# Engine choice for the small RMS-norm statistic adds in the two reciprocal-root helpers

A Trainium2 kernel in Tile, reviewed for correctness before it was run.

## The reference

~~~python
import math
import jax
import jax.numpy as jnp
from jax import lax
import numpy as np
D_MODEL = 1024
BATCH = 1
SEQ = 256
DEPTH = 2
MEM_LEN = 256
N_BRANCHES = 4
MIX_WIDTH = D_MODEL // N_BRANCHES
HEAD_DIM = 64
MIX_HEADS = MIX_WIDTH // HEAD_DIM
NSA_CMP_LEN = 32
NSA_CMP_STRIDE = 16
NSA_SLC_LEN = 64
NSA_TOP_N = 8
NSA_WINDOW = 512
Q_BLOCK = 128
FORCE_BONUS = 1e4
N_BUCKETS = 32
MAX_DISTANCE = 128
RET_CHUNK = 128
ROPE_BASE = 10000.0
RET_NORM_EPS = 1e-5
RWKV_DECAY_LORA = 32
RWKV_AAA_LORA = 32
RWKV_GATE_LORA = 64
RWKV_GN_EPS = 64e-5
RWKV_SIZES = (MIX_WIDTH, MIX_WIDTH, MIX_WIDTH, RWKV_DECAY_LORA, RWKV_AAA_LORA, RWKV_GATE_LORA)
RWKV_COLS = sum(RWKV_SIZES)
CONV_WIDTH = 3
XA_HEADS = 4
XA_HEAD_DIM = D_MODEL // XA_HEADS
D_FF = 4 * D_MODEL
IN_SIZES = (MIX_WIDTH, 6 * HEAD_DIM, 3 * MIX_HEADS, 4 * MIX_WIDTH, RWKV_COLS, 3 * MIX_WIDTH, N_BRANCHES * D_MODEL)
IN_COLS = sum(IN_SIZES)
RMS_EPS = 1e-6
NEG_INF = -1e30
kernel_name = 'hybrid_nsa_retention_rwkv7_shortconv_block'
def split_cols(z, sizes):
    return jnp.split(z, np.cumsum(sizes)[:-1].tolist(), axis=-1)
def rms_norm(x, g):
    xf = x.astype(jnp.float32)
    y = xf * lax.rsqrt(jnp.mean(xf * xf, axis=-1, keepdims=True) + RMS_EPS)
    return (y * g.astype(jnp.float32)).astype(x.dtype)
def head_norm(u, eps):
    mu = jnp.mean(u, axis=-1, keepdims=True)
    var = jnp.mean(jnp.square(u - mu), axis=-1, keepdims=True)
    return (u - mu) * lax.rsqrt(var + eps)
def t5_bucket(dist):
    n = jnp.maximum(dist, 0)
    max_exact = N_BUCKETS // 2
    nf = jnp.maximum(n, 1).astype(jnp.float32)
    large = max_exact + (jnp.log(nf / max_exact) / math.log(MAX_DISTANCE / max_exact)
                         * (N_BUCKETS - max_exact)).astype(jnp.int32)
    large = jnp.minimum(large, N_BUCKETS - 1)
    return jnp.where(n < max_exact, n, large)
def masked_softmax(s, valid):
    return jax.nn.softmax(jnp.where(valid, s, NEG_INF), axis=-1)
def nsa_mixer(q, kv, gate_logits, cmp_w, cmp_pe, rel_bias):
    B, S, H, Dh = q.shape
    dt = q.dtype
    f32 = jnp.float32
    scale = Dh ** -0.5
    k_c, v_c, k_s, v_s, k_w, v_w = jnp.split(kv, 6, axis=-1)
    n_cmp = (S - NSA_CMP_LEN) // NSA_CMP_STRIDE + 1
    cmp_start = jnp.arange(n_cmp) * NSA_CMP_STRIDE
    cmp_idx = cmp_start[:, None] + jnp.arange(NSA_CMP_LEN)[None, :]
    k_cmp = jnp.einsum('bnld,lde->bne', k_c[:, cmp_idx] + cmp_pe, cmp_w[0])
    v_cmp = jnp.einsum('bnld,lde->bne', v_c[:, cmp_idx] + cmp_pe, cmp_w[1])
    cmp_end = cmp_start + NSA_CMP_LEN - 1
    n_slc = S // NSA_SLC_LEN
    top_n = min(NSA_TOP_N, n_slc)
    slc_start = jnp.arange(n_slc) * NSA_SLC_LEN
    overlap = jnp.clip(jnp.minimum(cmp_start[:, None] + NSA_CMP_LEN, slc_start[None, :] + NSA_SLC_LEN)
                       - jnp.maximum(cmp_start[:, None], slc_start[None, :]), 0).astype(f32) / NSA_CMP_LEN
    k_blk = k_s.reshape(B, n_slc, NSA_SLC_LEN, Dh)
    v_blk = v_s.reshape(B, n_slc, NSA_SLC_LEN, Dh)
    b_idx = jnp.arange(B)[:, None, None]
    k_wp = jnp.pad(k_w, ((0, 0), (NSA_WINDOW, 0), (0, 0)))
    v_wp = jnp.pad(v_w, ((0, 0), (NSA_WINDOW, 0), (0, 0)))
    gates = jax.nn.sigmoid(gate_logits.astype(f32)).reshape(B, S, H, 3)
    n_qb = S // Q_BLOCK
    q_b = q.reshape(B, n_qb, Q_BLOCK, H, Dh).swapaxes(0, 1)
    g_b = gates.reshape(B, n_qb, Q_BLOCK, H, 3).swapaxes(0, 1)
    bias_f = rel_bias.astype(f32)
    def block_fn(args):
        qb, gb, bi = args
        t = bi * Q_BLOCK + jnp.arange(Q_BLOCK)
        d_c = t[:, None] - cmp_end[None, :]
        s_c = (jnp.einsum('bqhd,bnd->bhqn', qb, k_cmp).astype(f32) * scale
               + bias_f[t5_bucket(d_c)].transpose(2, 0, 1))
        p_c = masked_softmax(s_c, d_c >= 0) * (t >= NSA_CMP_LEN - 1)[:, None].astype(f32)
        o_c = jnp.einsum('bhqn,bnd->bqhd', p_c.astype(dt), v_cmp)
        imp = jnp.einsum('bhqn,nm->bqm', p_c, overlap)
        blk = jnp.arange(n_slc)
        cur = t // NSA_SLC_LEN
        forced = (blk[None, :] == 0) | (blk[None, :] == cur[:, None]) | (blk[None, :] == cur[:, None] - 1)
        imp = jnp.where(forced, imp + FORCE_BONUS, imp)
        imp = jnp.where(blk[None, :] <= cur[:, None], imp, NEG_INF)
        _, sel = lax.top_k(imp, top_n)
        k_g = k_blk[b_idx, sel].reshape(B, Q_BLOCK, top_n * NSA_SLC_LEN, Dh)
        v_g = v_blk[b_idx, sel].reshape(B, Q_BLOCK, top_n * NSA_SLC_LEN, Dh)
        pos_s = (sel[..., None] * NSA_SLC_LEN + jnp.arange(NSA_SLC_LEN)).reshape(B, Q_BLOCK, -1)
        d_s = t[None, :, None] - pos_s
        s_s = (jnp.einsum('bqhd,bqkd->bhqk', qb, k_g).astype(f32) * scale
               + bias_f[t5_bucket(d_s)].transpose(0, 3, 1, 2))
        p_s = masked_softmax(s_s, (d_s >= 0)[:, None])
        o_s = jnp.einsum('bhqk,bqkd->bqhd', p_s.astype(dt), v_g)
        k_wb = lax.dynamic_slice_in_dim(k_wp, bi * Q_BLOCK, NSA_WINDOW + Q_BLOCK, axis=1)
        v_wb = lax.dynamic_slice_in_dim(v_wp, bi * Q_BLOCK, NSA_WINDOW + Q_BLOCK, axis=1)
        pos_w = bi * Q_BLOCK - NSA_WINDOW + jnp.arange(NSA_WINDOW + Q_BLOCK)
        d_w = t[:, None] - pos_w[None, :]
        valid_w = (d_w >= 0) & (d_w < NSA_WINDOW) & (pos_w[None, :] >= 0)
        s_w = (jnp.einsum('bqhd,bkd->bhqk', qb, k_wb).astype(f32) * scale
               + bias_f[t5_bucket(d_w)].transpose(2, 0, 1))
        p_w = masked_softmax(s_w, valid_w)
        o_w = jnp.einsum('bhqk,bkd->bqhd', p_w.astype(dt), v_wb)
        out = gb[..., 0:1] * o_c + gb[..., 1:2] * o_s + gb[..., 2:3] * o_w
        return out.astype(dt)
    out = lax.map(block_fn, (q_b, g_b, jnp.arange(n_qb)))
    return out.swapaxes(0, 1).reshape(B, S, H * Dh)
def rotary(u, pos):
    half = u.shape[-1] // 2
    inv_freq = ROPE_BASE ** (-jnp.arange(half, dtype=jnp.float32) / half)
    ang = pos.astype(jnp.float32)[:, None] * inv_freq[None, :]
    cos = jnp.cos(ang)[None, :, None, :]
    sin = jnp.sin(ang)[None, :, None, :]
    u1, u2 = u[..., :half], u[..., half:]
    return jnp.concatenate([u1 * cos - u2 * sin, u2 * cos + u1 * sin], axis=-1)
def retention_mixer(q, k, v, g, norm_g):
    B, S, C = q.shape
    H = C // HEAD_DIM
    f32 = jnp.float32
    pos = jnp.arange(S)
    qh = rotary(q.reshape(B, S, H, HEAD_DIM).astype(f32), pos) * HEAD_DIM ** -0.5
    kh = rotary(k.reshape(B, S, H, HEAD_DIM).astype(f32), pos)
    vh = v.reshape(B, S, H, HEAD_DIM).astype(f32)
    L = min(RET_CHUNK, S)
    nc = S // L
    lg = jnp.log(1.0 - 2.0 ** (-5.0 - jnp.arange(H, dtype=f32)))
    n = jnp.arange(L, dtype=f32)
    diff = n[:, None] - n[None, :]
    inner_decay = jnp.where(diff >= 0, jnp.exp(jnp.maximum(diff, 0.0)[None] * lg[:, None, None]), 0.0)
    q_decay = jnp.exp((n + 1.0)[None, :] * lg[:, None])
    k_decay = jnp.exp((L - 1.0 - n)[None, :] * lg[:, None])
    chunk_decay = jnp.exp(L * lg)
    def to_chunks(u):
        return u.reshape(B, nc, L, H, HEAD_DIM).transpose(1, 0, 3, 2, 4)
    def step(state, inp):
        qc, kc, vc = inp
        att = jnp.einsum('bhld,bhmd->bhlm', qc, kc) * inner_decay
        o = (jnp.einsum('bhlm,bhmd->bhld', att, vc)
             + jnp.einsum('bhld,bhde->bhle', qc, state) * q_decay[None, :, :, None])
        state = (state * chunk_decay[None, :, None, None]
                 + jnp.einsum('bhmd,bhme->bhde', kc * k_decay[None, :, :, None], vc))
        return state, o
    state0 = jnp.zeros((B, H, HEAD_DIM, HEAD_DIM), f32)
    _, o = lax.scan(step, state0, (to_chunks(qh), to_chunks(kh), to_chunks(vh)))
    o = o.transpose(1, 0, 3, 2, 4).reshape(B, S, H, HEAD_DIM)
    o = head_norm(o, RET_NORM_EPS) * norm_g.astype(f32).reshape(H, HEAD_DIM)
    return (jax.nn.silu(g.astype(f32)) * o.reshape(B, S, C)).astype(q.dtype)
def rwkv7_mixer(z, mu, w0, w2, a0, a2, g2, k_k, k_a, r_k, ln_g, ln_b):
    B, S, _ = z.shape
    C = MIX_WIDTH
    H = C // HEAD_DIM
    N = HEAD_DIM
    dt = z.dtype
    f32 = jnp.float32
    zf = z.astype(f32)
    zf = zf + (jnp.pad(zf, ((0, 0), (1, 0), (0, 0)))[:, :-1] - zf) * mu
    r, k, v, wl, al, gl = split_cols(zf, RWKV_SIZES)
    w_log = -jax.nn.softplus(-(w0 + jnp.tanh(wl) @ w2)) - 0.5
    decay = jnp.exp(-jnp.exp(w_log))
    a = jax.nn.sigmoid(a0 + al @ a2)
    g = jax.nn.sigmoid(gl) @ g2
    kk = (k * k_k).reshape(B, S, H, N)
    kk = kk / jnp.maximum(jnp.sqrt(jnp.sum(kk * kk, axis=-1, keepdims=True)), 1e-12)
    k = k * (1.0 + (a - 1.0) * k_a)
    def heads(u):
        return u.reshape(B, S, H, N)
    rh, wh, kh, vh, ah = heads(r), heads(decay), heads(k), heads(v), heads(a)
    def seq_first(u):
        return u.transpose(1, 0, 2, 3)
    def step(state, inp):
        r_t, w_t, k_t, v_t, kk_t, a_t = inp
        sa = jnp.einsum('bhvk,bhk->bhv', state, -kk_t)
        state = (state * w_t[:, :, None, :]
                 + sa[..., None] * (kk_t * a_t)[:, :, None, :]
                 + v_t[..., None] * k_t[:, :, None, :])
        return state, jnp.einsum('bhvk,bhk->bhv', state, r_t)
    state0 = jnp.zeros((B, H, N, N), f32)
    xs = (seq_first(rh), seq_first(wh), seq_first(kh), seq_first(vh), seq_first(kk), seq_first(ah))
    _, y = lax.scan(step, state0, xs)
    y = y.transpose(1, 0, 2, 3)
    y = head_norm(y, RWKV_GN_EPS) * ln_g.astype(f32).reshape(H, N) + ln_b.astype(f32).reshape(H, N)
    y = y + jnp.sum(rh * kh * r_k.astype(f32).reshape(H, N), axis=-1, keepdims=True) * vh
    return (y.reshape(B, S, C) * g).astype(dt)
def short_conv_mixer(z, conv_w):
    b_g, c_g, xt = jnp.split(z, 3, axis=-1)
    u = c_g * xt
    C = u.shape[-1]
    y = lax.conv_general_dilated(u, conv_w[:, None, :].astype(u.dtype), window_strides=(1,),
                                 padding=[(CONV_WIDTH - 1, 0)],
                                 dimension_numbers=('NWC', 'WIO', 'NWC'),
                                 feature_group_count=C)
    return b_g * y
def cross_attention(h, m, wq, wkv, wo):
    B, S, D = h.shape
    M = m.shape[1]
    q = (h @ wq).reshape(B, S, XA_HEADS, XA_HEAD_DIM)
    k, v = jnp.split(m @ wkv, 2, axis=-1)
    k = k.reshape(B, M, XA_HEADS, XA_HEAD_DIM)
    v = v.reshape(B, M, XA_HEADS, XA_HEAD_DIM)
    s = jnp.einsum('bshd,bmhd->bhsm', q, k).astype(jnp.float32) * XA_HEAD_DIM ** -0.5
    p = jax.nn.softmax(s, axis=-1).astype(h.dtype)
    o = jnp.einsum('bhsm,bmhd->bshd', p, v).reshape(B, S, D)
    return o @ wo
def setup_inputs(seed: int = 0) -> dict:
    key = jax.random.key(seed)
    ks = iter(jax.random.split(key, 48))
    f32 = jnp.float32
    def nrm(shape, scale):
        return scale * jax.random.normal(next(ks), shape, f32)
    def gain(shape):
        return 1.0 + 0.02 * jax.random.normal(next(ks), shape, f32)
    def unif(shape, lo, hi):
        return jax.random.uniform(next(ks), shape, f32, lo, hi)
    return {
        'x': nrm((BATCH, SEQ, D_MODEL), 1.0),
        'mem': nrm((BATCH, MEM_LEN, D_MODEL), 1.0),
        'ln_mix_pre': gain((DEPTH, D_MODEL)),
        'w_in': nrm((DEPTH, D_MODEL, IN_COLS), D_MODEL ** -0.5),
        'nsa_cmp_w': nrm((DEPTH, 2, NSA_CMP_LEN, HEAD_DIM, HEAD_DIM), (NSA_CMP_LEN * HEAD_DIM) ** -0.5),
        'nsa_cmp_pe': nrm((DEPTH, NSA_CMP_LEN, HEAD_DIM), 0.02),
        'rel_bias': nrm((N_BUCKETS, MIX_HEADS), 0.5),
        'ret_norm_g': gain((DEPTH, MIX_WIDTH)),
        'rwkv_mu': unif((DEPTH, RWKV_COLS), 0.0, 1.0),
        'rwkv_w0': unif((DEPTH, MIX_WIDTH), -6.0, 1.0),
        'rwkv_w2': nrm((DEPTH, RWKV_DECAY_LORA, MIX_WIDTH), 0.1),
        'rwkv_a0': nrm((DEPTH, MIX_WIDTH), 0.1),
        'rwkv_a2': nrm((DEPTH, RWKV_AAA_LORA, MIX_WIDTH), 0.1),
        'rwkv_g2': nrm((DEPTH, RWKV_GATE_LORA, MIX_WIDTH), RWKV_GATE_LORA ** -0.5),
        'rwkv_k_k': 0.85 + 0.02 * jax.random.normal(next(ks), (DEPTH, MIX_WIDTH), f32),
        'rwkv_k_a': gain((DEPTH, MIX_WIDTH)),
        'rwkv_r_k': nrm((DEPTH, MIX_WIDTH), 0.1),
        'rwkv_ln_g': gain((DEPTH, MIX_WIDTH)),
        'rwkv_ln_b': nrm((DEPTH, MIX_WIDTH), 0.02),
        'conv_w': nrm((DEPTH, CONV_WIDTH, MIX_WIDTH), CONV_WIDTH ** -0.5),
        'w_branch': nrm((DEPTH, N_BRANCHES, MIX_WIDTH, D_MODEL), MIX_WIDTH ** -0.5),
        'w_mix_out': nrm((DEPTH, D_MODEL, D_MODEL), D_MODEL ** -0.5),
        'ln_mix_post': gain((DEPTH, D_MODEL)),
        'ln_xa_pre': gain((DEPTH, D_MODEL)),
        'ln_mem': gain((DEPTH, D_MODEL)),
        'xa_wq': nrm((DEPTH, D_MODEL, D_MODEL), D_MODEL ** -0.5),
        'xa_wkv': nrm((DEPTH, D_MODEL, 2 * D_MODEL), D_MODEL ** -0.5),
        'xa_wo': nrm((DEPTH, D_MODEL, D_MODEL), D_MODEL ** -0.5),
        'ln_xa_post': gain((DEPTH, D_MODEL)),
        'ln_mlp_pre': gain((DEPTH, D_MODEL)),
        'mlp_w1': nrm((DEPTH, D_MODEL, D_FF), D_MODEL ** -0.5),
        'mlp_w2': nrm((DEPTH, D_FF, D_MODEL), D_FF ** -0.5),
        'ln_mlp_post': gain((DEPTH, D_MODEL)),
    }
def reference(x, mem, ln_mix_pre, w_in, nsa_cmp_w, nsa_cmp_pe, rel_bias, ret_norm_g,
              rwkv_mu, rwkv_w0, rwkv_w2, rwkv_a0, rwkv_a2, rwkv_g2, rwkv_k_k, rwkv_k_a, rwkv_r_k,
              rwkv_ln_g, rwkv_ln_b, conv_w, w_branch, w_mix_out, ln_mix_post,
              ln_xa_pre, ln_mem, xa_wq, xa_wkv, xa_wo, ln_xa_post,
              ln_mlp_pre, mlp_w1, mlp_w2, ln_mlp_post):
    B, S, _ = x.shape
    for l in range(DEPTH):
        h = rms_norm(x, ln_mix_pre[l])
        z = h @ w_in[l]
        z_q, z_kv, z_g, z_ret, z_rwkv, z_conv, z_gate = split_cols(z, IN_SIZES)
        o_nsa = nsa_mixer(z_q.reshape(B, S, MIX_HEADS, HEAD_DIM), z_kv, z_g,
                          nsa_cmp_w[l], nsa_cmp_pe[l], rel_bias)
        r_q, r_k, r_v, r_g = jnp.split(z_ret, 4, axis=-1)
        o_ret = retention_mixer(r_q, r_k, r_v, r_g, ret_norm_g[l])
        o_rwkv = rwkv7_mixer(z_rwkv, rwkv_mu[l], rwkv_w0[l], rwkv_w2[l], rwkv_a0[l], rwkv_a2[l],
                             rwkv_g2[l], rwkv_k_k[l], rwkv_k_a[l], rwkv_r_k[l],
                             rwkv_ln_g[l], rwkv_ln_b[l])
        o_conv = short_conv_mixer(z_conv, conv_w[l])
        gates = jax.nn.sigmoid(z_gate).reshape(B, S, N_BRANCHES, D_MODEL)
        branches = (o_nsa, o_ret, o_rwkv, o_conv)
        merged = gates[:, :, 0] * (branches[0] @ w_branch[l, 0])
        for m in range(1, N_BRANCHES):
            merged = merged + gates[:, :, m] * (branches[m] @ w_branch[l, m])
        x = x + rms_norm(merged @ w_mix_out[l], ln_mix_post[l])
        h = rms_norm(x, ln_xa_pre[l])
        mn = rms_norm(mem, ln_mem[l])
        x = x + rms_norm(cross_attention(h, mn, xa_wq[l], xa_wkv[l], xa_wo[l]), ln_xa_post[l])
        h = rms_norm(x, ln_mlp_pre[l])
        x = x + rms_norm(jnp.square(jax.nn.relu(h @ mlp_w1[l])) @ mlp_w2[l], ln_mlp_post[l])
    return x
_drawn_inputs = setup_inputs
def setup_inputs(seed=0):
    import zlib
    import numpy as np
    out = dict(_drawn_inputs(seed))
    spreads = {}
    factors = {'nsa_cmp_pe': 6.53,
     'ret_norm_g': 6.147,
     'rwkv_w2': 3.752,
     'rwkv_a0': 3.23,
     'rwkv_k_k': 7.062,
     'rwkv_k_a': 5.346,
     'rwkv_ln_g': 7.007,
     'rwkv_ln_b': 7.231,
     'ln_mix_post': 2.776,
     'ln_xa_pre': 3.319,
     'ln_xa_post': 3.205,
     'ln_mlp_pre': 3.456,
     'ln_mlp_post': 3.692}
    for name, (base, spread) in spreads.items():
        noise = np.random.default_rng([zlib.crc32(name.encode()), seed]).standard_normal(out[name].shape)
        drawn = base * np.exp(spread * noise) if base else spread * noise
        out[name] = jnp.asarray(drawn.astype(out[name].dtype))
    for name, factor in factors.items():
        out[name] = (out[name] * factor).astype(out[name].dtype)
    return out
~~~

## The kernel before

This version passed the check below.

Parts that the change does not touch are left out, as marked.

~~~python
import math
from contextlib import contextmanager
import numpy as np
import concourse.bass as bass
import concourse.tile as tile
from concourse import mybir
from concourse.masks import make_identity
F32 = mybir.dt.float32
F32R = mybir.dt.float32r
BF16 = mybir.dt.bfloat16
AF = mybir.ActivationFunctionType
OP = mybir.AluOpType
AX = mybir.AxisListType
PSUM = bass.MemoryType.PSUM
DRAM = bass.MemoryType.DRAM
D = 1024
T = 256
DEPTH = 2
H = 4
UNIT = 1024
C = 64
RMS_EPS = 1e-6
NEG = -1e30
O_Q, O_KC, O_KS, O_VS, O_KW, O_VW, O_NG = 0, 256, 384, 448, 512, 576, 640
O_RQ, O_RK, O_RV, O_RG = 652, 908, 1164, 1420
O_RW, O_CV, O_Z = 1676, 2572, 3340
HALVES = (slice(0, 64), slice(64, 128))
# ... lines 28 to 31 left out
NT_CHUNKS = ((0, 3), (3, 3), (6, 2))
RWKV_ORDER = (6, 2, 3, 0, 1, 4, 5)
Z_ORDER = (3, 1, 0, 2)
WARM_UP = 18
# ... lines 36 to 106 left out
UNITS = unit_specs()
ORDER = unit_order()
USIZE = {k: u[2] * len(u[3]) for k, u in UNITS.items()}
PC = {}
# ... lines 111 to 114 left out
NPC = _n
ROWS = ["ln_mix_pre", "ln_mix_post", "ln_xa_pre", "ln_xa_post", "ln_mlp_pre", "ln_mlp_post"]
# ... lines 117 to 181 left out
CONSTS, COFF = build_consts()
LATER = ("dec", "ohr")
NCKEEP = COFF["dec"][0]
def body(nc, tc, wts, x, mem, memT, pc, rows, r256, cmpw, cmpe, relb, lora, cst, out, dbg=None):
    from contextlib import ExitStack
    with ExitStack() as ctx:
        sb = {n: ctx.enter_context(tc.tile_pool(name=n, bufs=1)) for n in STRETCH}
        ps = ctx.enter_context(tc.tile_pool(name="ps", bufs=4, space=PSUM))
        dr = ctx.enter_context(tc.tile_pool(name="dr", bufs=1, space=DRAM))
        ctx.enter_context(tc.manual_schedule())
        Prog(nc, tc, sb, ps, dr, wts, x, mem, memT, pc, rows, r256, cmpw, cmpe, relb, lora, cst, out, dbg).run()
NB = {"raw": 5, "hi": 8, "lo": 8, "g8": 7, "g4": 12, "g2": 13, "g1": 5, "s": 14, "x8": 6,
      "p1": 1, "tok1": 1, "tok2": 1, "lk": 1, "ng": 1}
NPS = {"A": 4, "B": 2, "C": 2, "S": 8}
POOL_OF = {"raw": "k4", "hi": "k4", "lo": "k4", "g4": "k4", "A": "bank", "B": "bank", "C": "bank", "S": "bank"}
NSLOT = {**NB, **NPS, "k4": 23, "bank": 8}
STRETCH = {"base": ("Gc", "der"), "k4": ("k4",), "g2": ("g2",), "step": ("tok10", "tok20", "x80"), "g8": ("g8",),
           "back": ("p10", "s2"), "g8s": ("g84", "g85", "g86"),
           "sb": ()}
HOME = {tag: s for s, tags in STRETCH.items() for tag in tags}
LEAD = 24
PIECES = ((0, 2), (2, 2), (4, 4))
KEEP = 1000.0
TICK = 10.24 / 3
WARM = 3060
LAT = {"PE": 0.2, "ACT": 0.2, "DVE": 0.2, "POOL": 0.2, "DMA": 2.5}
OWN = {"PE": 0.0, "ACT": 0.15, "DVE": 0.13, "POOL": 0.1, "DMA": 2.5}
# ... lines 209 to 507 left out
SPLIT_RANK = (-1, 2.5, 8, 10)
# ... lines 509 to 517 left out
class Prog:
# ... lines 519 to 542 left out
    def dve(self, cost, out, ins, emit):
        return self.s.add("DVE", cost, [out], ins, emit)
    def tt(self, out, a, b, op, pool=False):
        e = self.nc.gpsimd if pool else self.nc.vector
        f = lambda: e.tensor_tensor(real(out), real(a), real(b), op)
        if pool:
            return self.s.add("POOL", 0.15 + self.free(out) / 500, [out], [a, b], f)
        return self.dve(0.07 + self.free(out) / 960, out, [a, b], f)
    def stt(self, out, a, s, b, op0, op1):
        f = lambda: self.nc.vector.scalar_tensor_tensor(real(out), real(a), real(s), real(b), op0=op0, op1=op1)
        return self.dve((0.13 if isinstance(s, V) else 0.07) + self.free(out) / 960, out, [a, s, b], f)
    def ts(self, out, a, s1, s2=None, op0=OP.mult, op1=None, pool=False):
        e = self.nc.gpsimd if pool else self.nc.vector
        kw = {} if op1 is None else {"op1": op1}
        f = lambda: e.tensor_scalar(real(out), real(a), real(s1), real(s2), op0=op0, **kw)
        if pool:
            return self.s.add("POOL", 0.7 + self.free(out) / 800, [out], [a, s1, s2], f)
        return self.dve((0.13 if isinstance(s1, V) else 0.07) + self.free(out) / 1900, out, [a, s1, s2], f)
# ... lines 561 to 635 left out
    def bank(self, tag, shape=(128, 512)):
        return self.tile(shape, tag)
    def place(self, t, i=None):
        if t.dram:
            return self.drp.tile(list(t.shape), t.dtype, name=t.name, tag=t.name)
        tag = t.name if i is None else "%s%d" % (t.phys, i)
        if t.psum:
            return self.psp.tile(list(t.shape), t.dtype, name=t.name, tag=tag, bufs=1)
        pool = self.sbp[HOME.get(tag, HOME.get(t.phys, "sb"))]
        return pool.tile(list(t.shape), t.dtype, name=t.name, tag=tag, bufs=1)
    def small(self, n):
        return self.tile([128, n], "s")
# ... lines 648 to 651 left out
            self.mm(out, sl, mh, False, stop)
    def split(self, hi, lo, src, scale=None):
        if scale is None:
            return self.act(hi, src), self.tt(lo, src, hi.bitcast(F32), OP.subtract)
        return self.act(hi, src, scale=scale), self.stt(lo, src, scale, hi.bitcast(F32), OP.mult, OP.subtract)
    def pow_rstd(self, out, ss, mul, eps):
        t = self.small(ss.shape[-1])
        self.ts(t, ss, mul, eps, OP.mult, OP.add, pool=True)
        self.rpow(out, t)
    def dump(self, name, ap):
        if name in self.dbg:
            for d, a in zip(self.dbg[name], ap) if isinstance(ap, list) else [(self.dbg[name], ap)]:
                self.s.add("DMA", 0.1, [], [a], lambda d=d, a=a: self.nc.sync.dma_start(d, real(a)))
    def unit(self, l, name):
        i = self.taken
        assert ORDER[i] == (l, name), (ORDER[i], l, name)
        self.taken += 1
        n = USIZE[name]
        old = self.rank("split")
        raw = self.tile([128, UNIT], "raw")
        hi = self.tile([128, UNIT], "hi", F32R)
        lo = self.tile([128, UNIT], "lo", F32R)
        d = self.dma(raw[:, :n], self.wts[i, :, :n], lead=False)
        a, b = self.split(hi[:, :n], lo[:, :n], raw[:, :n])
        b.unit = i
        for op, last in zip((d, a, b), self.lastsplit):
            op.deps.setdefault(last, -9.0)
        self.lastsplit = d, a, b
        self.rank(old)
        self.unitmark = i
        return hi, lo
    def ftile(self, l, name, moving, dst):
        hi, lo = self.unit(l, name)
        mh, ml = moving
        for k0 in range(0, 8, 2):
            with self.together():
                for k in (k0, k0 + 1):
                    self.mm3(dst, hi[:, k * 128:(k + 1) * 128], lo[:, k * 128:(k + 1) * 128], mh[:, k, :], ml[:, k, :],
                             k == 0, k == 7)
    def tokchunk(self, l, names, ks, n, act, banks):
        hh, hl = act
        for name, (k0, nk) in zip(names, ks):
            hi, lo = self.unit(l, name)
            for t in range(2):
                s = slice(t * 128, t * 128 + 128)
                for kk in range(nk):
                    k = k0 + kk
                    cs = slice(kk * n, kk * n + n)
                    self.mm3(banks[t][:, :n], hh[:, k, s], hl[:, k, s], hi[:, cs], lo[:, cs], k == 0, k == 7)
    def setup(self):
        self.pct = self.keep([128, DEPTH, NPC], "pct")
        self.warm_up()
        xr = self.x.rearrange("o (t p) d -> p (o t) d", p=128)
        self.xt = [self.keep([128, D], "x%d" % t) for t in range(2)]
        for t in range(2):
            for c, eng in enumerate((self.nc.sync, self.nc.scalar)):
                cs = slice(512 * c, 512 * c + 512)
                self.dma(self.xt[t][:, cs], xr[:, t, cs], eng=eng)
        self.dma(self.pct, self.pc)
        self.ident = self.keep([128, 128], "ident")
        self.s.add("POOL", 0.5, [self.ident], [], lambda: make_identity(self.nc, real(self.ident)))
        self.mhalf = self.keep([128, 8], "mhalf")
        self.junk = self.keep([128, 512], "junk", BF16)
        self.junk.t.sink = True
        self.memset(self.mhalf, -0.5)
    def warm_up(self):
        z = self.tile([128, 512], "g1", BF16)
        self.dve(0.2, z, [], lambda: self.nc.vector.memset(real(z), 0.0))
        p = self.bank("C")
        for _ in range(WARM_UP):
            self.pe(512 / 2400, p, [z], lambda: self.nc.tensor.matmul(real(p), real(z[:, :128]), real(z),
                                                                      start=True, stop=True), 512)
    def setup2(self):
        ck = self.keep([128, NCKEEP], "ck")
        self.dma(ck, self.cst[:, :NCKEEP])
        self.c = {k: ck[:, o:o + w] for k, (o, w) in COFF.items() if k not in LATER}
        self.c["ident"] = self.ident
        self.der = self.keep([128, DEPTH, 13], "der")
        for l in range(DEPTH):
            self.ts(self.der[:, l, 0:7], self.pcol(l, "mu", 7), -1.0, 1.0, OP.mult, OP.add)
            self.ts(self.der[:, l, 7:9], self.pcol(l, "a0", 2), 0.5)
            self.ts(self.der[:, l, 9:11], self.pcol(l, "ka", 2), 0.5)
            self.ts(self.der[:, l, 11:13], self.pcol(l, "ka", 2), -0.5, 1.0, OP.mult, OP.add)
    def pcol(self, l, name, n=1, i=0):
        o = PC[name] + i
        return self.pct[:, l, o:o + n]
    def bias_tables(self):
        oh = self.tile([128, 512], "g2")
        o0 = COFF["ohr"][0]
        self.dma(oh[:33], self.cst[:33, o0:o0 + 512])
        rel = self.small(4)
        self.memset(rel[32:33], NEG)
        self.dma(rel[:32], self.relb)
        p = self.bank("C")
        self.mm(p[:H], rel[:33], oh[:33])
        fr = self.tile([128, 512], "g2")
        self.act(fr[:H], p[:H])
        row, self.scr = self.dram([H, 512], "row"), self.dram([128, H * 512], "scr")
        self.dma(row, fr[:H])
        def rows():
            a = real(row)
            return bass.AP(tensor=a.tensor, offset=a.offset, ap=[[0, 128], [1, H * 512]])
        self.dma(self.scr, rows, ins=[row])
        self.bias()
        self.Gc = self.keep([128, H, 16], "Gc")
        self.memset(self.Gc, NEG)
        self.vcopy(self.Gc[:, :, 0:7], self.G[:, :, 159:T:16])
    def bias(self):
        def src():
            a = real(self.scr)
            return bass.AP(tensor=a.tensor, offset=a.offset + 127, ap=[[H * 512 - 1, 128], [512, H], [1, T]])
        self.G = self.tile([128, H, T], "g4")
        self.dma(self.G, src, ins=[self.scr])
    def bcast_row(self, l, name, tag="g4"):
        g = self.tile([128, D], tag)
        i = l * len(ROWS) + ROWS.index(name)
        src = bass.AP(tensor=self.rows.tensor, offset=self.rows.offset + i * D, ap=[[0, 128], [1, D]])
        self.dma(g, src)
        return g
    def r256_row(self, l, i):
        g = self.tile([128, T], "g1")
        src = bass.AP(tensor=self.r256.tensor, offset=self.r256.offset + (l * 3 + i) * T, ap=[[0, 128], [1, T]])
        self.dma(g, src)
        return g
    def sumsq(self, src_list):
        acc = self.small(2)
        for i, s in enumerate(src_list):
            j = self.junk
            self.act(j, s, AF.Square, scale=D ** -0.5, accum=acc[:, i:i + 1])
        return acc
    def rstd(self, acc):
        v, r = self.small(1), self.small(1)
        self.ts(v, acc[:, 0:1], acc[:, 1:2], RMS_EPS, OP.add, OP.add, pool=True)
        self.rpow(r, v)
        return r
    def to_hT_half(self, t, q, src, hT, scale=None):
        self.to_hT(t, 4 * q, 4, src, hT, scale)
    def to_hT(self, t, k, n, src, hT, scale=None):
        hh, hl = hT
        p = self.bank("C", (128, n, 128))
        for j in range(n):
            if scale is None:
                self.tr(p[:, j], src[:, j * 128:(j + 1) * 128])
            else:
                self.mm(p[:, j], src[:, j * 128:(j + 1) * 128], scale)
        s = slice(t * 128, t * 128 + 128)
        self.split(hh[:, k:k + n, s], hl[:, k:k + n, s], p)
    def new_hT(self, still=False):
        hT = self.tile([128, 8, T], "g8", F32R), self.tile([128, 8, T], "g8", F32R)
        if not still:
            for t in hT:
                t.t.likes = range(4)
        return hT
    def pre(self, t, g, hT, normed, out):
        x = self.xt[t]
        xg = self.tile([128, D], "g4")
        scale = None
        if normed:
            for s in (slice(0, 512), slice(512, 1024)):
                self.tt(xg[:, s], x[:, s], g[:, s], OP.mult)
            scale = self.tile([128, 128], "g1")
            self.ts(scale, self.ident, self.rstd(self.sumsq([x[:, :512], x[:, 512:]])))
            for q in range(2):
                self.to_hT_half(t, q, xg[:, 512 * q:512 * q + 512], hT, scale)
            return
        for k, n in PIECES:
            s = slice(128 * k, 128 * (k + n))
            self.x_new(t, s)
            self.tt(xg[:, s], x[:, s], g[:, s], OP.mult)
            self.to_hT(t, k, n, xg[:, s], hT)
        old = self.rank(3)
        if normed is False:
            out[t] = self.rstd(self.sumsq([x[:, :512], x[:, 512:]]))
        else:
            ss = self.sumsq([x[:, :512], x[:, 512:]])
            v, e = self.small(1), self.small(1)
            self.ts(v, ss[:, 0:1], ss[:, 1:2], RMS_EPS, OP.add, OP.add, pool=True)
            self.ts(e, v, v, D * RMS_EPS, OP.mult, OP.mult, pool=True)
            out[t] = e
        self.rank(old)
    def pre_first(self, hT):
        dg = []
        for t, x in enumerate(self.xt):
            if t == 0:
                acc = self.sumsq([x[:, :512], x[:, 512:]])
            else:
                acc = self.small(2)
                sq = self.tile([128, 512], "g2")
                self.stt(sq, x[:, :512], 1.0 / D, x[:, :512], OP.mult, OP.mult)
                self.red(acc[:, 0:1], sq, OP.add)
                j = self.junk
                self.act(j, x[:, 512:], AF.Square, scale=D ** -0.5, accum=acc[:, 1:2])
            dg.append(self.tile([128, 128], "g1"))
            self.ts(dg[-1], self.ident, self.rstd(acc))
        ps = [self.bank("A", (128, 2, T)) for _ in range(4)]
        for t in range(2):
            for q, p in enumerate(ps):
                for k in range(2):
                    i = 128 * (2 * q + k)
                    self.mm(p[:, k, 128 * t:128 * t + 128], self.xt[t][:, i:i + 128], dg[t])
        for q, p in enumerate(ps):
            for k in range(2):
                self.split(hT[0][:, 2 * q + k], hT[1][:, 2 * q + k], p[:, k], self.pcol(0, "g_pre", 1, 2 * q + k))
    def post_bank(self, st, i, bank, g, cs=None):
        if not st:
            st.extend((self.small(4), self.tile([128, D], "g4")))
        acc, yg = st
        cs = cs or slice(512 * i, 512 * i + 512)
        j = self.junk[:, :cs.stop - cs.start]
        self.act(j, bank, AF.Square, accum=acc[:, i:i + 1])
        self.stt(yg[:, cs], bank, 32.0, g[:, cs], OP.mult, OP.mult)
    def post_scale(self, st, eps):
        a, b = st[0] if isinstance(st[0], tuple) else (st[0][:, 0:1], st[0][:, 1:2])
        v, rr = self.small(1), self.small(1)
        self.ts(v, a, b, eps, OP.add, OP.add, pool=True)
        self.rpow(rr, v)
        return rr
    def post(self, t, st, eps, out=None, after=None):
        self.step = st[1], self.post_scale(st, eps)
        for i in range(2):
            cs = slice(512 * i, 512 * i + 512)
            op = self.x_new(t, cs)
            if after is not None:
                self.s.dep(op, after, -9.0)
            if out is not None:
                self.dma(out[:, cs], self.xt[t][:, cs])
    def x_new(self, t, cs):
        yg, rr = self.step
        x = self.xt[t]
        return self.stt(x[:, cs], yg[:, cs], rr, x[:, cs], OP.mult, OP.add)
    def boundary(self, t, st, eps, gpre, hT, normed, rs):
        if normed:
            self.post(t, st, eps)
        else:
            self.step = st[1], self.post_scale(st, eps)
        self.pre(t, gpre, hT, normed, rs)
    def at(self, rank, f, *args):
        old = self.rank(rank)
        f(*args)
        self.rank(old)
    def wide(self, l, names, act, gpost, done):
        banks = [[self.bank("A") for _ in range(2)] for _ in range(2)]
        ah, al = act
        for half in range(2):
            ks = range(4 * half, 4 * half + 4)
            us = []
            for t in range(2):
                s = slice(t * 128, t * 128 + 128)
                st = []
                order = [(k, c) for k in ks for c in range(2)]
                if half:
                    order = [(k, c) for c in range(2) for k in ks]
                for k, c in order:
                    j = k - 4 * half
                    if len(us) == j:
                        us.append(self.unit(l, names[k]))
                    cs = slice(512 * c, 512 * c + 512)
                    self.mm3(banks[t][c], ah[:, k, s], al[:, k, s], us[j][0][:, cs], us[j][1][:, cs], k == 0, k == 7)
                    if k == 7:
                        self.at(-1, self.post_bank, st, c, banks[t][c], gpost)
                if half:
                    done(t, st)
    def rwkv_proj(self, l, hT):
        g2 = lambda: self.tile([128, 2, T], "g2")
        zr, zk, zv = g2(), g2(), g2()
        zl = self.tile([128, T], "g1")
        dst = {0: zr[:, 0], 1: zr[:, 1], 2: zk[:, 0], 3: zk[:, 1], 4: zv[:, 0], 5: zv[:, 1], 6: zl}
        for i in RWKV_ORDER:
            p = self.bank("A")[:, :T]
            self.ftile(l, ("rwkv", i), hT, p)
            d = dst[i]
            self.act(d, p, scale=self.der[:, l, i:i + 1])
            self.stt(d[:, 1:], p[:, :T - 1], self.pcol(l, "mu", 1, i), d[:, 1:], OP.mult, OP.add)
        self.at(1, self.rwkv, l, zr, zk, zv, zl)
    def rwkv(self, l, zr, zk, zv, zl):
        c = self.c
        B = lambda *a: self.bank("B", *a)
        g2 = lambda: self.tile([128, 2, T], "g2")
        der, pcol = self.der, self.pcol
        lor = self.tile([128, 3, T], "g4")
        self.dma(lor, self.lora[l])
        w2x, a2, gg = (lor[:, i] for i in range(3))
        tw = self.tile([128, T], "g1")
        self.memset(tw, 1.0)
        self.act(tw[0:32], zl[0:32], AF.Tanh)
        sgl = self.tile([128, T], "g1")
        self.act(sgl, zl, AF.Tanh, scale=0.5)
        self.ts(sgl, sgl, 1.0, None, OP.add, pool=True)
        p, pg = B((128, 2, T)), B((128, 2, T))
        with self.together():
            for t in range(2):
                for r, to, a, b in ((HALVES[0], p, tw, w2x), (HALVES[1], pg, sgl, gg)):
                    self.mm(to[:, t], a[r, t * 128:t * 128 + 128], b[r])
        gt = g2()
        self.act(gt, pg, scale=0.5)
        dw = g2()
        self.act(dw, p, AF.Tanh, scale=0.5)
        self.ts(dw, dw, 1.0, None, OP.add)
        p = B((128, 2, T))
        for a in range(2):
            self.mm(p[:, a], a2[:, a * 128:a * 128 + 128], zl)
        tha = g2()
        for a in range(2):
            self.act(tha[:, a], p[:, a], AF.Tanh, bias=der[:, l, 7 + a:8 + a], scale=0.5)
        ps = [B((128, 2, 2, 64)) for _ in HALVES]
        with self.together(True):
            for a in range(2):
                for t in range(2):
                    for f in HALVES:
                        for r, p in zip(HALVES, ps):
                            self.mm(p[f, a, t], dw[r, t, a * 128 + f.start:a * 128 + f.stop], c["tri"][r])
        P1 = self.once([128, 2, 4, 65], "p1")
        self.memset(P1[:, :, :, 0:1], 1.0)
        pinv = g2()
        pinv5 = pinv.rearrange("p a (t r u) -> p a t r u", t=2, r=2)
        for i, p in enumerate(ps):
            self.act(P1[:, :, i::2, 1:], p, AF.Exp)
        for i, p in enumerate(ps):
            self.act(pinv5[:, :, :, i], p, AF.Exp, scale=-1.0)
        kk, sq = g2(), g2()
        for a in range(2):
            self.act(kk[:, a], zk[:, a], scale=pcol(l, "kk", 1, a))
            self.act(sq[:, a], zk[:, a], AF.Square, scale=pcol(l, "kk", 1, a))
        ps = [B((128, 2, 2)) for _ in HALVES]
        with self.together(True):
            for a in range(2):
                for t in range(2):
                    for u in HALVES:
                        for s, r in enumerate(HALVES):
                            self.mm(ps[s][u, a, t:t + 1], sq[r, a, t * 128 + u.start:t * 128 + u.stop],
                                    c["head2"][r, s:s + 1])
        ih = self.small(8)
        for s, p in enumerate(ps):
            self.ts(ih[:, s::2], p.rearrange("p a t -> p (a t)"), 1e-24, 2.0, OP.max, OP.mult)
        self.recip(ih, ih)
        invs = [B((128, 2, 2, 64)) for _ in HALVES]
        with self.together(True):
            for a in range(2):
                for t in range(2):
                    for s, f in enumerate(HALVES):
                        i = 4 * a + 2 * t + s
                        for r, p in zip(HALVES, invs):
                            self.mm(p[f, a, t], ih[r, i:i + 1].to_broadcast([64, 64]), c["ident"][r, r])
        ra = self.tile([128, 2, 2, 2, 128], "g4")
        def rav(a, i):
            return ra[:, a, :, i, :].rearrange("p t (c u) -> p t c u", c=2)
        for a in range(2):
# ... lines 999 to 1011 left out
        AK = self.tile([128, 8, 2, 64], "g4")
        AB = self.tile([128, 8, 2, 64], "g4")
        AL = self.tile([128, 8, 64], "g2")
        bcn = lambda n, k: c[n][:, None, :].to_broadcast([128, k, c[n].shape[1]])
        par2 = (slice(0, 64), slice(64, 128))
        low, up = self.tile([128, 8, 64], "g2"), self.tile([128, 8, 64], "g2")
# ... lines 1018 to 1039 left out
        for low8, m in ((True, low), (False, up)):
            blk = self.tile([128, 8, 8], "x8")
            self.red(blk, m.rearrange("p m (b u) -> p m u b", b=8), OP.add)
            rows = self.tile([128, 7, 64], "g2")
# ... lines 1044 to 1048 left out
            X8 = self.tile([128, 8, 8], "x8")
            self.act(X8, c["row8"][:, None, :].to_broadcast([128, 8, 8]))
            inv8.append((low8, X8, p.rearrange("p k (m u) -> p k m u", u=8)))
        for i in range(7):
            for low8, X8, p in inv8:
# ... lines 1054 to 1056 left out
                v = self.tile([128, 8, 8], "x8")
                self.tt(v[:, :, :n], p[:, k - 1 if low8 else k, :, sl], X8[:, :, k:k + 1].to_broadcast([128, 8, n]), OP.mult)
                self.tt(X8[:, :, sl], X8[:, :, sl], v[:, :, :n], OP.add)
        R, RT = self.tile([128, 8, 64], "g2"), self.tile([128, 8, 64], "g2")
# ... lines 1061 to 1072 left out
        for a in range(2):
            self.ts(indr[:, 2 * a:2 * a + 2], c["head2"], pcol(l, "rk", 1, a), pool=True)
        def quad(lhsT, rhs, n, swap=False):
            pe, po = (B((128, 4, n)) for _ in range(2))
# ... lines 1077 to 1089 left out
        KB, VU = (self.tile([128, 4, T], "g4") for _ in range(2))
        rhs = self.tile([128, 8, 128], "g4")
# ... lines 1092 to 1124 left out
        odd = lambda n, tag: self.tile([128, 4, n], tag)
        T1, T1s, RTs = self.tile([128, 8, 64], "g2"), odd(64, "g1"), odd(64, "g1")
# ... lines 1127 to 1130 left out
        RB, QB, QBs = self.tile([128, 8, 64], "g2"), self.tile([128, 8, 64], "g2"), odd(64, "g1")
# ... lines 1132 to 1138 left out
        X1, X1s = self.tile([128, 8, 128], "g4"), odd(128, "g2")
# ... lines 1140 to 1143 left out
        X, Xs = self.tile([128, 8, 128], "g4"), odd(128, "g2")
# ... lines 1145 to 1154 left out
        for t in range(2):
            for a in range(2):
                mc = self.tile([128, 128], "g1")
# ... lines 1158 to 1165 left out
        S = Sprev = None
        for ci in range(4):
# ... lines 1168 to 1184 left out
            if ci < 3:
# ... lines 1186 to 1193 left out
                else:
                    src = self.tile([128, 2, 64], "g1")
                    for h in HALVES:
                        self.tt(src[h], pS[h], S[h, :, h], OP.add)
                Sn = self.tile([128, 2, 128], "g1")
# ... lines 1199 to 1225 left out
            if ci < 3:
                S = Sn
# ... lines 1228 to 1238 left out
    def head_norm(self, o, y, eps):
# ... lines 1240 to 1242 left out
        self.red(s, y8, OP.add)
        self.ts(s, s, 1.0 / 64)
        self.tt(o8, y8, s[:, :, None].to_broadcast([128, 8, 64]), OP.subtract)
        sq = self.tile([128, 8, 64], "g2")
# ... lines 1247 to 1249 left out
        r = self.small(8)
        self.pow_rstd(r, v, 1.0 / 64, eps)
        self.tt(o8, o8, r[:, :, None].to_broadcast([128, 8, 64]), OP.mult)
    def o_split(self, o, tag):
        oh, ol = self.tile([128, 2, T], "g2", F32R), self.tile([128, 2, T], "g2", F32R)
# ... lines 1255 to 1270 left out
    def nsa_proj(self, l, hT):
        q = self.tile([128, 2, T], "g2")
# ... lines 1273 to 1276 left out
        pair = lambda: [self.tile([128, 2, T], "g2", F32R) for _ in range(2)]
        qs = self.tile([128, 2, 2, T], "g4", F32R)
# ... lines 1279 to 1282 left out
        L = self.once([128, 2, 8, 32], "lk")
# ... lines 1284 to 1298 left out
    def nsa_start(self, l):
# ... lines 1300 to 1304 left out
        for kv in range(2):
            cw = self.tile([128, 8, 128], "g4")
# ... lines 1307 to 1309 left out
        self.act(gates, tk2[:, :, 320:332], AF.Tanh, scale=0.5)
        self.ts(gates, gates, 0.5, 0.5, OP.mult, OP.add)
        Y = self.tile([128, 128], "g1")
        p = Cb()
# ... lines 1314 to 1334 left out
        vcm = self.tile([128, 4, 64], "g1")
        self.tt(vcm, p[:, None, :].to_broadcast([128, 4, 64]), c["vmask"][:, :, None].to_broadcast([128, 4, 64]), OP.mult)
        sT = self.tile([128, T], "g1")
        for t in range(2):
            ts = slice(t * 128, t * 128 + 128)
            s = self.tile([128, 4, 32], "g1")
            self.memset(s, 0.0)
# ... lines 1342 to 1360 left out
            self.tr(p, s.rearrange("p h n -> p (h n)"))
            self.act(sT[:, ts], p)
        out = self.tile([128, 2, T], "g2", F32R), self.tile([128, 2, T], "g2", F32R)
        for a in range(2):
            self.nsa_pair(a, gates, vcm, sT, out)
        self.o[0] = out
    def nsa_pair(self, a, gates, vcm, sc, out):
# ... lines 1368 to 1370 left out
        for po in (slice(0, 64), slice(64, 128)):
            h = 2 * a + po.start // 64
            sT = self.tile([128, 2, 384], "g4")
            sTs.append((h, po, sT))
            for t in range(2):
# ... lines 1376 to 1381 left out
                s = self.tile([128, 2, nk], "g2")
# ... lines 1383 to 1388 left out
                self.recip(w, sm)
                self.tt(w, w, gates[:, t, 3 * h + 1:3 * h + 3], OP.mult, pool=True)
                for b in range(2):
                    self.ts(s[:, b], s[:, b], w[:, b:b + 1])
                pT = Cb((128, 2, nk))
                for b in range(2):
# ... lines 1395 to 1408 left out
    def ret_proj(self, l, hT):
        self.rot = []
        for i in range(2):
            u = self.tile([128, 2, T], "g2")
# ... lines 1413 to 1417 left out
    def ret(self, l):
        c = self.c
        tk1, tk2 = self.tok
        sg = self.tile([128, 2, T], "g2")
# ... lines 1422 to 1426 left out
        for u in self.rot:
            v = self.tile([128, 2, T], "g2")
# ... lines 1429 to 1436 left out
        dec = self.tile([128, H, T], "g4")
        o = COFF["dec"][0]
        self.dma(dec.rearrange("p h m -> p (h m)"), self.cst[:, o:o + H * T])
        o = self.tile([128, 2, T], "g2")
        scores = {}
        for h in range(4):
# ... lines 1443 to 1453 left out
            at = self.tile([128, 384], "g2")
# ... lines 1455 to 1468 left out
    def conv(self, l, hT):
# ... lines 1470 to 1475 left out
        bg = self.tile([128, 2, T], "g2")
        self.act(bg, self.cp)
        pair(1)
        u = self.tile([128, 2, T], "g2")
# ... lines 1480 to 1482 left out
        y = self.tile([128, 2, T], "g2")
# ... lines 1484 to 1489 left out
        oh, ol = self.tile([128, 2, T], "g2", F32R), self.tile([128, 2, T], "g2", F32R)
        self.split(oh, ol, y)
        self.o[3] = oh, ol
    def mix(self, l, hT):
# ... lines 1494 to 1506 left out
        acc = self.tile([128, 2, D], "g8")
        def combine(mi, m, cc, t, zb, u):
            oh, ol = self.o[m]
            s = slice(t * 128, t * 128 + 128)
            th = self.tile([128, 512], "g2")
            self.act(th, zb, AF.Tanh, scale=0.5)
            pb = self.bank("A")
            for k in range(2):
                cs = slice(k * 512, k * 512 + 512)
                self.mm3(pb, oh[:, k, s], ol[:, k, s], u[0][:, cs], u[1][:, cs], k == 0, k == 1)
            d = acc[:, t, 512 * cc:512 * cc + 512]
            if mi == 0:
                self.stt(d, th, 1.0, pb, OP.add, OP.mult)
# ... lines 1520 to 1524 left out
        def merge(t):
            for q in range(2):
                self.to_hT_half(t, q, acc[:, t, 512 * q:512 * q + 512], mT)
        for mi, m in enumerate(Z_ORDER):
            if mi == 3:
                self.at(5, self.mem_prep, l)
            for cc in range(2):
# ... lines 1532 to 1540 left out
                for t in range(2):
# ... lines 1542 to 1553 left out
                    self.at(0, merge, t)
        self.dump("merged", acc)
        gpost = self.bcast_row(l, "ln_mix_post")
        gpre = self.bcast_row(l, "ln_xa_pre")
        xT = self.new_hT()
        self.hT, self.rs = xT, {}
        def done(t, st):
            self.at(-1, self.boundary, t, st, 4 * D * RMS_EPS, gpre, xT, False, self.rs)
        self.wide(l, [("mo", k) for k in range(8)], mT, gpost, done)
        self.dump("x_mix", self.xt)
    def mem_prep(self, l, whole=False):
        mr = self.mem.rearrange("o (t p) d -> p (o t) d", p=128)
        if l == 0:
            self.mrstd = self.keep([128, T], "mrstd")
            p = self.bank("C", (128, T))
            for t in range(2):
                m = self.tile([128, D], "g4")
# ... lines 1571 to 1575 left out
        self.mraw = self.tile([128, 8, T], "g8") if whole else None
        for i in range(0, 8, 2):
            m = self.mraw[:, i:i + 2] if whole else self.tile([128, 2, T], "g2")
# ... lines 1579 to 1585 left out
    def half(self):
        return [self.tile([128, 1024], "g4", F32R).rearrange("p (k m) -> p k m", k=4) for _ in range(2)]
    def ftile_whole(self, l, name, moving, dst):
# ... lines 1589 to 1592 left out
        raw = self.tile([128, UNIT], "raw")
# ... lines 1594 to 1601 left out
    def kpairs(self, l, pairs, spill=None, whole=False):
        for i in pairs:
# ... lines 1604 to 1611 left out
            else:
                k = self.tile([128, 2, T], "g2")
# ... lines 1614 to 1620 left out
    def vchunk(self, l, cc, tag):
# ... lines 1622 to 1624 left out
        self.Vt[cc] = [self.tile([128, 2, 512], "g4", F32R) for _ in range(2)]
        for t in range(2):
            self.split(*[v[:, t] for v in self.Vt[cc]], banks[t])
    def xattn(self, l):
# ... lines 1629 to 1632 left out
        for t in range(2):
            rs[t] = self.small(2)
            self.ts(rs[t][:, 0:1], rstd[t], 1.0 / 16, pool=True)
            self.ts(rs[t][:, 1:2], rstd[t], -1.0 / 16, pool=True)
        pTs = {}
        def soft(hp, t):
            KT, q = self.KT[hp], qT[hp]
            if t == 0:
                pTs[hp] = [self.tile([128, 2, 2, T], "g4", F32R) for _ in range(2)]
            ts = slice(t * 128, t * 128 + 128)
            p = self.bank("B", (128, 2, T))
            for hh in range(2):
                for dt in range(2):
                    i = 2 * hh + dt
                    self.mm3(p[:, hh], q[0][:, i, ts], q[1][:, i, ts], KT[0][:, i], KT[1][:, i], dt == 0, dt == 1)
            mx, sm = self.small(2), self.small(2)
            self.red(mx, p, OP.max)
            self.ts(mx, mx, rs[t][:, 1:2])
            s = self.tile([128, 2, T], "g2")
            for hh in range(2):
                self.act(s[:, hh], p[:, hh], AF.Exp, bias=mx[:, hh:hh + 1], scale=rs[t][:, 0:1], accum=sm[:, hh:hh + 1])
            self.recip(sm, sm)
            for hh in range(2):
                self.ts(s[:, hh], s[:, hh], sm[:, hh:hh + 1])
            pp = self.bank("C", (128, 2, 2, 128))
            for hh in range(2):
                for mt in range(2):
                    self.tr(pp[:, mt, hh], s[:, hh, mt * 128:mt * 128 + 128])
            self.split(*[v[:, :, :, ts] for v in pTs[hp]], pp)
        def values(hp, oT):
            for hh in range(2):
# ... lines 1664 to 1671 left out
        for hp in range(2):
            if l == 1:
                for i in (2 * hp, 2 * hp + 1):
                    k = self.tile([128, 2, T], "g2")
# ... lines 1676 to 1697 left out
        def done(t, st):
            self.at(-1, self.boundary, t, st, D * RMS_EPS, gpre, hT, None, self.rs)
        self.wide(l, [("xo", k) for k in range(8)], oT, gpost, done)
        self.dump("x_xa", self.xt)
# ... lines 1702 to 1707 left out
    def wpair(self, l, j):
# ... lines 1709 to 1712 left out
        b, c = self.tile([128, UNIT], "raw"), self.tile([128, 512], "g2")
        t13, t24 = self.tile([128, 1024], "g4"), self.tile([128, 1024], "g4")
# ... lines 1715 to 1721 left out
        B = [self.tile([128, UNIT], t, F32R) for t in ("hi", "lo")]
        C = [self.tile([128, 512], "g2", F32R) for _ in range(2)]
        u, w = self.tile([128, 2, 1024], "g8", F32R), self.tile([128, 2, 1024], "g8", F32R)
        U, W = [u[:, 0], u[:, 1]], [w[:, 0], w[:, 1]]
# ... lines 1726 to 1746 left out
    def mlp(self, l):
        hT, rstd = self.hT, self.rs
        left = {}
        def whole(put):
            a = self.tile([128, 4, 128], "g4")
            put(a, 3)
            hl = [self.tile([128, 4, 128], "g2", F32R) for _ in range(2)]
            self.split(*hl, a)
            left[15] = [[v[:, i] for v in hl] for i in range(4)]
        def factors(j, put):
            a = put if isinstance(put, V) else self.tile([128, 8, 128], "g4")
# ... lines 1758 to 1764 left out
            hl = [self.tile([128, 7, 128], "g4", F32R) for _ in range(2)]
# ... lines 1766 to 1768 left out
        def up(j):
# ... lines 1770 to 1772 left out
            r = self.tile([128, 2, T], "g2")
# ... lines 1774 to 1782 left out
        def up_rows():
            us = []
            rs = [self.tile([128, 8, 128], "g4") for _ in range(2)]
            for t in range(2):
                ts = slice(128 * t, 128 * t + 128)
                zb = self.bank("A")
                for i in range(4):
                    if t == 0:
                        us.append(self.unit(l, ("w1t", 2 * i)))
                    for k in (2 * i, 2 * i + 1):
                        cs = slice(512 * (k % 2), 512 * (k % 2) + 512)
                        self.mm3(zb, hT[0][:, k, ts], hT[1][:, k, ts], us[i][0][:, cs], us[i][1][:, cs], k == 0, k == 7)
                r = self.tile([128, 512], "g2")
                self.act(r, zb, AF.Relu)
# ... lines 1797 to 1828 left out
        g2 = lambda: self.tile([128, 512], "g2")
# ... lines 1830 to 1871 left out
        else:
# ... lines 1873 to 1877 left out
            for q in range(2):
# ... lines 1879 to 1883 left out
                c = self.tile([128, 256], "g1")
                added = self.tt(c, u6[:, cs], b, OP.add)
                self.post_bank(st[1], 2 * q, c, gpost, cs)
                if q == 0:
                    self.tt(first, st[1][0][:, 0:1], st[1][0][:, 1:2], OP.add, pool=True)
                self.rank(old)
            self.rank(-1.5)
# ... lines 1891 to 1957 left out
def kernel(**inputs):
# ... lines 1959 to 1962 left out
    aps = {k: nc.dram_tensor(k, v.shape, mybir.dt.from_np(v.dtype), kind="ExternalInput").ap()
           for k, v in arrays.items()}
    out = nc.dram_tensor("out", (1, T, D), F32, kind="ExternalOutput").ap()
# ... lines 1966 to 1970 left out
~~~

## The change

The helpers `rstd` and `post_scale` each add two sums of squares and an epsilon, then raise the result to the power −1/2. In `rstd` and `post_scale` this [128, 1] add moves from GpSimd to the Vector engine. The kernel's own cost table charges 0.7 µs plus size for a GpSimd `tensor_scalar` and about 0.13 µs for a Vector one with a pointer scalar. The aim is to shorten the serial chain from the last matmul of a block through the norm to the next block's first transpose.

~~~diff
--- before.py
+++ after.py
@@ -780,9 +780,9 @@
             self.act(j, s, AF.Square, scale=D ** -0.5, accum=acc[:, i:i + 1])
         return acc
     def rstd(self, acc):
         v, r = self.small(1), self.small(1)
-        self.ts(v, acc[:, 0:1], acc[:, 1:2], RMS_EPS, OP.add, OP.add, pool=True)
+        self.ts(v, acc[:, 0:1], acc[:, 1:2], RMS_EPS, OP.add, OP.add)
         self.rpow(r, v)
         return r
     def to_hT_half(self, t, q, src, hT, scale=None):
         self.to_hT(t, 4 * q, 4, src, hT, scale)
@@ -862,9 +862,9 @@
         self.stt(yg[:, cs], bank, 32.0, g[:, cs], OP.mult, OP.mult)
     def post_scale(self, st, eps):
         a, b = st[0] if isinstance(st[0], tuple) else (st[0][:, 0:1], st[0][:, 1:2])
         v, rr = self.small(1), self.small(1)
-        self.ts(v, a, b, eps, OP.add, OP.add, pool=True)
+        self.ts(v, a, b, eps, OP.add, OP.add)
         self.rpow(rr, v)
         return rr
     def post(self, t, st, eps, out=None, after=None):
         self.step = st[1], self.post_scale(st, eps)
~~~

## The check

The check is the build for the chip, then a run in the instruction-level simulator with its race detector on. The run must end, and the outputs must be finite and agree with the reference within bounds. The ways it can end:

A. it passes
B. a data race: two accesses to the same memory (SBUF, PSUM or DRAM) that nothing orders, a PSUM bank conflict among them
C. a semaphore race: a wait that different increments can meet, or an increment or clear that is not ordered with a wait and can change what the wait sees
D. deadlock or hang: instructions wait on each other for ever, whether the build finds the cycle, the simulator stops, or the run times out
E. NaN or inf turns up in an output or on the way
F. wrong values: finite, but they differ from the reference by more than the check allows
G. a read of memory that was never written or still holds another tile's data, or an access out of bounds
H. the build refuses the kernel: no space, an operand or instruction that the hardware rules do not allow, or a check of the builder such as low-precision accumulation
I. the chip stops the program with an error

## The review, before the run

**Operand legality.** `ts` builds `e.tensor_scalar(real(out), real(a), real(s1), real(s2), op0=op0, **kw)` for either engine, so only the engine changes.
- In `rstd` the operands are a [128, 1] column, a [128, 1] pointer scalar and the immediate `RMS_EPS`.
- In `post_scale`, `eps` is a float at the two visible `boundary` calls. After cross-attention, `pre` stores `out[t] = e`, a [128, 1] tile, which the MLP can pass as `eps`. That gives two pointer scalars.
- The Trainium skill's "VectorE: DVE Perf Modes" allows two pointer scalars if they share a dtype. `small(n)` passes no dtype, and neighbouring tiles name one only for F32R or BF16, so both are fp32.
- All operands come from `small` tiles in SBUF, start at partition 0 and cover 128 partitions. No PSUM operand or differing start quadrant arises.

**Same-engine read after write.** In `pre_first` for t = 1, `self.red(acc[:, 0:1], sq, OP.add)` writes one column, apparently on Vector, and ACT writes the other through `accum=acc[:, 1:2]`. The add now follows its producer on the same engine and reads one column as stream and one as pointer scalar. That hazard is real on silicon without a wait.
- `dve` passes `[a, s1, s2]` as inputs, so the scheduler sees all three reads.
- The framework derives semaphores from tile accesses, same-engine ones included.
- The version that passed already relies on this: `self.red(mx, p, OP.max)` then `self.ts(mx, mx, rs[t][:, 1:2])`, and `self.ts(ih[:, s::2], …)` then `self.recip(ih, ih)`.

**Cross-engine order.** `v` is written by Vector and read by `rpow`, whose body is not shown. If that is on GpSimd, a same-engine edge becomes a cross-engine one, again derived from the access. The result goes to the same readers as before, such as `x_new` and `self.ts(scale, self.ident, …)`. In the tuple branch, `first` is written by a GpSimd `tt` and now read by Vector, which is also tracked.

**Slots.** Both helpers still take two `s` tiles from 14 slots, and tile lifetimes gain no reader. The program order of `unit` calls is unchanged, so `assert ORDER[i] == (l, name)` holds. `junk` is a declared sink, and its visible writers remain the ACT `Square` calls.

**Schedule and space.** This deserves the least trust. `self.s.add` feeds a list scheduler whose body is not shown, and shorter costs shift issue times and slot choices throughout the kernel.
- A greedy order could fill a small class such as `g1` (5 slots) or `bank` (8) and get stuck while building. Nothing in the change adds a holder. It moves one [128, 1] operation and shortens its modelled time by over half a microsecond.
- A slot tag is sized by its largest tile, so another assignment could raise SBUF use. The large classes are about 23×4 KiB, 13×2 KiB and 7×8 KiB, or 174 KiB, before the kept tiles, so space is tight.
- The `k4` tags hold mostly [128, 1024] fp32 tiles. The `g2` and `g1` tags repeatedly hold 2 KiB and 1 KiB maxima. The `s` tiles seen are at most 8 fp32 values, or 32 bytes. The sizes should already be at their maxima.
- `HOME` places named slots such as `s2` in fixed pools, but by tag. Tile contents do not affect it.

**PSUM.** The moved operation touches no bank. Banks may be released at other times, but the same access tracking orders their reuse.

**Numerics.** (a + b) + eps is two fp32 adds in the same order. Any rounding difference would be around one unit in the last place, well below the split-matmul error. Both columns are written before the add, so no unwritten bytes are read. The input to the power stays positive.

**Verdict.** Operands, ordering, slots and numerics close. Only the hidden scheduler's reaction remains open.

A 0.89, B 0.01, C 0.01, D 0.04, E 0.005, F 0.015, G 0.005, H 0.02, I 0.005

Forecast: A.

## The result

The version passed the check. It also gave the right result on a Trainium2 chip.

## An earlier try

An earlier version of this change was refused by the build:

~~~text
AssertionError: tensor_scalar on nc.gpsimd: op0=add and op1=pow must each be one of bypass, add, subtract, mult, max, min, is_equal, is_gt, is_ge, is_le, is_lt, the Pool engine's TENSOR_SCALAR op set (neuron-cc: NCC_IXCG966 "Instruction engine check failed (Pool)"; a bit-vector op pair is a Vector-engine-only form there, NCC_IBIR766). not_equal and the bit-vector ops run on nc.vector.tensor_scalar; divide, pow, mod and abs_max on neither engine's tensor_scalar
  line 192, in body: Prog(nc, tc, sb, ps, dr, wts, x, mem, memT, pc, rows, r256, cmpw, cmpe, relb, lora, cst, out, dbg).run()
  line 1912, in run: self.s.run()
  line 472, in run: op.emit()
  line 557, in <lambda>: f = lambda: e.tensor_scalar(real(out), real(a), real(s1), real(s2), op0=op0, **kw)
~~~

From that version to this one:

~~~diff
--- before.py
+++ after.py
@@ -774,23 +774,21 @@
         self.dma(g, src)
         return g
     def sumsq(self, src_list):
         acc = self.small(2)
         for i, s in enumerate(src_list):
             j = self.junk
             self.act(j, s, AF.Square, scale=D ** -0.5, accum=acc[:, i:i + 1])
         return acc
     def rstd(self, acc):
-        return self.rsum(acc[:, 0:1], acc[:, 1:2], RMS_EPS)
-    def rsum(self, a, b, eps):
         v, r = self.small(1), self.small(1)
-        self.ts(v, a, eps, None, OP.add, pool=True)
-        self.ts(r, b, v, -0.5, OP.add, OP.pow, pool=True)
+        self.ts(v, acc[:, 0:1], acc[:, 1:2], RMS_EPS, OP.add, OP.add)
+        self.rpow(r, v)
         return r
     def to_hT_half(self, t, q, src, hT, scale=None):
         self.to_hT(t, 4 * q, 4, src, hT, scale)
     def to_hT(self, t, k, n, src, hT, scale=None):
         hh, hl = hT
         p = self.bank("C", (128, n, 128))
         for j in range(n):
             if scale is None:
                 self.tr(p[:, j], src[:, j * 128:(j + 1) * 128])
@@ -858,19 +856,22 @@
         if not st:
             st.extend((self.small(4), self.tile([128, D], "g4")))
         acc, yg = st
         cs = cs or slice(512 * i, 512 * i + 512)
         j = self.junk[:, :cs.stop - cs.start]
         self.act(j, bank, AF.Square, accum=acc[:, i:i + 1])
         self.stt(yg[:, cs], bank, 32.0, g[:, cs], OP.mult, OP.mult)
     def post_scale(self, st, eps):
         a, b = st[0] if isinstance(st[0], tuple) else (st[0][:, 0:1], st[0][:, 1:2])
-        return self.rsum(a, b, eps)
+        v, rr = self.small(1), self.small(1)
+        self.ts(v, a, b, eps, OP.add, OP.add)
+        self.rpow(rr, v)
+        return rr
     def post(self, t, st, eps, out=None, after=None):
         self.step = st[1], self.post_scale(st, eps)
         for i in range(2):
             cs = slice(512 * i, 512 * i + 512)
             op = self.x_new(t, cs)
             if after is not None:
                 self.s.dep(op, after, -9.0)
             if out is not None:
                 self.dma(out[:, cs], self.xt[t][:, cs])
~~~

## Which parts matter

Each of these was run through the same check:

- the change without its part at lines 784 to 784 (from `self.ts(v, acc[:, 0:1], acc[:, 1:2], RMS_EPS, OP.add, OP.add, pool=Tru`) of the kernel before: passed the check
- the change without its part at lines 866 to 866 (from `self.ts(v, a, b, eps, OP.add, OP.add, pool=True)`) of the kernel before: passed the check

## Why

The change keeps a legal instruction and moves it to an engine that accepts it. `ts` picks `e = self.nc.gpsimd if pool else self.nc.vector` and emits the same `tensor_scalar` with the same operands. The printed code already runs both operations on the Vector engine: `self.ts(dw, dw, 1.0, None, OP.add)` has an add in first place, and `self.ts(gates, gates, 0.5, 0.5, OP.mult, OP.add)` has one in second place.

The earlier try decides where the edge lies. It folded the power into the second instruction, `self.ts(r, b, v, -0.5, OP.add, OP.pow, pool=True)`, and the build refused `op1=pow` on GpSimd. The same message says pow works on "neither engine's tensor_scalar". Dropping `pool=True` from that line would therefore not have saved it, going by the message; that variant was not run. The accepted version keeps only the adds in `tensor_scalar` and leaves the power to `rpow`, whose body is left out above.

**Inputs.** The two columns of `acc` come from ACT through `accum=acc[:, i:i + 1]`. In `pre_first` at t = 1, column 0 comes instead from the reduction `self.red(acc[:, 0:1], sq, OP.add)`, whose body is left out and which apparently runs on Vector. The Vector branch of `ts` ends in `self.dve(..., out, [a, s1, s2], f)`, so the stream and both scalars are declared to the kernel's scheduler. The framework then derives semaphores from the tile accesses, on the same engine as well as across engines. Had `s1` been missing from that list, the kernel's scheduler, if it tracks columns rather than whole tiles, could have emitted the add before the write of column 1, and the add would then have read bytes not yet written; not run.

**Output.** `v` is now written by Vector and read by `rpow`. Whichever engine that uses, the read is an access to a tracked tile.

**Operands.** In `rstd` the scalars are one [128, 1] column and an immediate. In `post_scale`, `eps` is a number at both printed `boundary` calls. `pre` also stores a [128, 1] tile, `out[t] = e`, for the MLP. If that tile reaches `post_scale`, the instruction has two pointer scalars, both from `small` as far as the printed lines show; what the tuple branch receives is left out. All printed operands lie in SBUF and start at partition 0.

**Slots.** Each helper still takes two `s` tiles, and no tile gains a reader. The modelled cost of each moved add falls from about 0.70 µs to 0.13 µs, which can reorder the whole schedule. Whether a new order fits its slots cannot be read from the printed lines, because the scheduler body is left out. The runs answer it: the full change built and passed, and so did each half alone. Three different placements of the adds all found a schedule.

**Numbers.** The expression is (a + b) + eps in the same order on both engines, so at most rounding could differ.

The evidence does not settle whether the change is faster, since no timing is shown. It also does not show how close the scheduler came to running out of slots or space.

## On a chip

This version also gave the right result on a Trainium2 chip. A same-engine read after write with no semaphore can go wrong on a chip. The Trainium skill's "VectorE: DVE Perf Modes" reports stale values on silicon for a `tensor_reduce` statistic used as the next operation's scalar operand, and for a copy of the tail of a tile just written. If `red` runs on Vector, the move creates a same-engine read in `pre_first` (`red`, then the add), here with the statistic as the stream operand. The chip result agrees with the framework having put a wait there, but does not prove it, since an operation scheduled between the two could also have removed the hazard.

## The review in hindsight

The forecast was right. The deciding step was reading `ts` and `dve` and finding that "the scheduler sees all three reads", followed by the check of the same-engine pair `red` then add against pairs that the passing version already used. The review also kept the remaining risk on the hidden scheduler, which the three passing runs then answered.

One step was thin. Under operand legality it wrote "so only the engine changes" and checked shapes, partitions and scalar dtypes, but never the operation pair against the new engine. The earlier try shows that the build tests this for GpSimd, and its message names limits for Vector as well. The closing lines were printed: `self.ts(dw, dw, 1.0, None, OP.add)` and `self.ts(gates, gates, 0.5, 0.5, OP.mult, OP.add)` both run on Vector.

It also spoke of moving "one [128, 1] operation". The change edits two helpers that are called many times, so the schedule had more room to shift than that phrase suggests.

## What to carry to other kernels

When an instruction moves between engines or two are fused, check the pair of operations against the target engine's accepted set as well as shapes and dtypes. Here add with pow was refused on GpSimd, and the message bars pow from the Vector form too, while add with add passed on both engines. When the move puts producer and consumer of a [P, 1] statistic on one engine, look for what gives the read a wait or an explicit drain, because the drain that follows every Vector op by itself does not make it safe. Where a hidden scheduler places the work, only a build shows that the new order fits.
